# A change to a kernel

A Trainium2 kernel in Tile for eight cores. Each change is traced through the code before it is run; then its result is given, and at the end why.

## The inputs

From the reference program:

~~~python
D_MODEL = 1024
BATCH = 1
SEQ = 256
DEPTH = 2
EPS = 1e-6
SB_HEADS = 8
SB_HEAD_DIM = D_MODEL // 16
SB_WIDTH = SB_HEADS * SB_HEAD_DIM
SB_BLOCK = 128
GLA_HEADS = 4
GLA_DV = D_MODEL // 8
GLA_DK = GLA_DV // 2
GLA_KW = GLA_HEADS * GLA_DK
GLA_VW = GLA_HEADS * GLA_DV
GLA_GATE_RANK = 16
GLA_GATE_NORM = 16.0
GLA_CHUNK = 64
AB_SPLITS = [SB_WIDTH, 2 * SB_WIDTH, 3 * SB_WIDTH,
             3 * SB_WIDTH + GLA_KW, 3 * SB_WIDTH + 2 * GLA_KW,
             3 * SB_WIDTH + 2 * GLA_KW + GLA_VW,
             3 * SB_WIDTH + 2 * GLA_KW + 2 * GLA_VW]
AB_IN = 3 * SB_WIDTH + 2 * GLA_KW + 2 * GLA_VW + GLA_GATE_RANK
AB_MIX = SB_WIDTH + GLA_VW
SGU_WIDTH = 2 * D_MODEL
SGU_GROUPS = 8
SGU_GROUP_DIM = SGU_WIDTH // SGU_GROUPS
SGU_CHUNK = 128
PEER_HEADS = 8
PEER_TOPK = 16
N_KEYS = 128
N_EXPERTS = N_KEYS * N_KEYS
PEER_QDIM = 256
PEER_QHALF = PEER_QDIM // 2
PEER_TOKEN_BLOCK = 128
kernel_name = "hybrid_sb_gla_sgu_peer"
_drawn_inputs = setup_float32
def setup_float32(seed: int = 0) -> dict:
    key = jax.random.key(0)
    ks = jax.random.split(key, 20)
    n_even = (DEPTH + 1) // 2
    n_odd = DEPTH // 2
    nrm = jax.random.normal
    f32 = jnp.float32
    return {
        "x": nrm(ks[0], (BATCH, SEQ, D_MODEL), f32),
        "norm_mix": 1.0 + 0.02 * nrm(ks[1], (DEPTH, D_MODEL), f32),
        "norm_ffn": 1.0 + 0.02 * nrm(ks[2], (DEPTH, D_MODEL), f32),
        "ab_w_in": nrm(ks[3], (n_even, D_MODEL, AB_IN), f32) * D_MODEL ** -0.5,
        "ab_w_alpha2": nrm(ks[4], (n_even, GLA_GATE_RANK, GLA_KW), f32) * GLA_GATE_RANK ** -0.5,
        "ab_b_alpha2": 0.1 * nrm(ks[5], (n_even, GLA_KW), f32),
        "ab_gla_norm": 1.0 + 0.02 * nrm(ks[6], (n_even, GLA_VW), f32),
        "ab_w_out": nrm(ks[7], (n_even, AB_MIX, D_MODEL), f32) * AB_MIX ** -0.5,
        "c_w_in": nrm(ks[8], (n_odd, D_MODEL, 2 * SGU_WIDTH), f32) * D_MODEL ** -0.5,
        "c_v_norm": 1.0 + 0.02 * nrm(ks[9], (n_odd, SGU_WIDTH), f32),
        "c_w_spatial": nrm(ks[10], (n_odd, SGU_GROUPS, SGU_CHUNK, SGU_CHUNK), f32) * SGU_CHUNK ** -0.5,
        "c_b_spatial": 1.0 + 0.02 * nrm(ks[11], (n_odd, SGU_GROUPS, SGU_CHUNK), f32),
        "c_w_out": nrm(ks[12], (n_odd, SGU_WIDTH, D_MODEL), f32) * SGU_WIDTH ** -0.5,
        "peer_w_q": nrm(ks[13], (DEPTH, D_MODEL, PEER_HEADS * PEER_QDIM), f32) * D_MODEL ** -0.5,
        "peer_subkeys": nrm(ks[14], (DEPTH, PEER_HEADS, 2, N_KEYS, PEER_QHALF), f32) * PEER_QHALF ** -0.5,
        "peer_u": nrm(ks[15], (DEPTH, N_EXPERTS, D_MODEL), f32) * D_MODEL ** -0.5,
        "peer_v": nrm(ks[16], (DEPTH, N_EXPERTS, D_MODEL), f32) * PEER_HEADS ** -0.5,
        "final_norm": 1.0 + 0.02 * nrm(ks[17], (D_MODEL,), f32),
    }
def setup_float32(seed=0):
    import zlib
    import numpy as np
    out = dict(_drawn_inputs(seed))
    spreads = {}
    factors = {}
    for name, (base, spread) in spreads.items():
        noise = np.random.default_rng([zlib.crc32(name.encode()), seed]).standard_normal(out[name].shape)
        drawn = base * np.exp(spread * noise) if base else spread * noise
        out[name] = __import__('jax').numpy.asarray(drawn.astype(out[name].dtype))
    for name, factor in factors.items():
        out[name] = (out[name] * factor).astype(out[name].dtype)
    return out
def setup_inputs():
    return {k: jnp.asarray(v).astype(jnp.bfloat16) for k, v in setup_float32(0).items()}
~~~

## The kernel

This version passes the check below. Parts that the changes do not touch are left out, as marked.

~~~python
import concourse.bass as bass
import concourse.tile as tile
from concourse import mybir
ALL = ("core_a", "core_b", "hbm")
F32 = mybir.dt.float32
BF = mybir.dt.bfloat16
U16 = mybir.dt.uint16
U32 = mybir.dt.uint32
I32 = mybir.dt.int32
AF = mybir.ActivationFunctionType
OP = mybir.AluOpType
AX = mybir.AxisListType
GROUPS = [list(range(8))]
EPS = 1e-6
NEG = -3.0e38
def input_shard_spec():
    quad = ("core_a", "core_b")
    return {
        "peer_w_q": (None, None, ALL),
        "peer_subkeys": (None, ALL, None, None, None),
        "peer_u": (None, ALL, None),
        "peer_v": (None, ALL, None),
# ... lines 23 to 30 left out
    }
U8MASK = 0xFFFFFF80
PMASK = 0xFFFFFF00
FR = mybir.dt.float32r
def kernel(tc, ins, outs):
# ... lines 36 to 39 left out
    with ExitStack() as ctx:
        cp = ctx.enter_context(tc.sbuf_pool(name="const", bufs=1))
        wk = ctx.enter_context(tc.sbuf_pool(name="work", bufs=1))
        big = ctx.enter_context(tc.sbuf_pool(name="big", bufs=36))
        ps = ctx.enter_context(tc.psum_pool(name="ps", bufs=4))
        pt = ctx.enter_context(tc.psum_pool(name="pt", bufs=2))
        py = ctx.enter_context(tc.psum_pool(name="py", bufs=2))
        ctx.enter_context(tc.manual_schedule(engines={mybir.EngineType.SP, mybir.EngineType.PE}))
        def psum(shape, dt=F32):
            return ps.tile(shape, dt, name="pg")
        def warm(n):
            t = py.tile([128, 128], F32, name="yp")
            for _ in range(n):
                nc.tensor.matmul(t[:], lhsT=ident[:], rhs=ident[:], start=True, stop=True)
        def lnexp():
            nc.scalar.preload_act_table_set("natural_log_exp_and_others")
        gst = cp.tile([40, 128], BF, name="gst")
        nc.scalar.dma_start(out=gst[0:16, :], in_=ins["norm_mix"].rearrange("l (j c) -> (l j) c", c=128))
        nc.scalar.dma_start(out=gst[16:32, :], in_=ins["norm_ffn"].rearrange("l (j c) -> (l j) c", c=128))
        nc.scalar.dma_start(out=gst[32:40, :], in_=ins["final_norm"].rearrange("(j c) -> j c", c=128))
        xt = wk.tile([128, 2, 1024], BF, name="yrecv")
# ... lines 61 to 63 left out
        winb = wk.tile([128, 8, 576], BF, name="winb")
        win = cp.tile([128, 8, 576], FR, name="win")
# ... lines 66 to 84 left out
        xot = cp.tile([128, 2, 128], BF, name="xot")
        nc.sync.dma_start(out=xot[:], in_=xsrc[:, :, bass.ds(pid * 128, 128)])
        wal = cp.tile([16, 64], BF, name="wal")
        nc.sync.dma_start(out=wal[:], in_=ins["ab_w_alpha2"][0])
        vec = cp.tile([128, 4], BF, name="vec")
        nc.vector.memset(vec[:], 0.0)
        with nc.allow_non_contiguous_dma(reason="small column vectors"):
            nc.sync.dma_start(out=vec[64:128, 0:1], in_=ins["ab_b_alpha2"].rearrange("o c -> c o"))
            nc.sync.dma_start(out=vec[64:128, 1:2], in_=ins["ab_gla_norm"].rearrange("o c -> c o"))
            nc.sync.dma_start(out=vec[:, 2:4], in_=ins["c_v_norm"].rearrange("o (k c) -> c (o k)", c=128))
        wo = cp.tile([128, 8, 128], BF, name="wo")
# ... lines 96 to 98 left out
        def load_u(l, rng):
            for i in rng:
                t = big.tile([128, 1024], BF, name="b")
                nc.sync.dma_start(out=t[:], in_=ins["peer_u"][l, i * 128:(i + 1) * 128, :])
                uraw[l][i] = t
        def load_v(l, rng):
            for i in rng:
                t = big.tile([128, 1024], BF, name="b")
                nc.sync.dma_start(out=t[:], in_=ins["peer_v"][l, i * 128:(i + 1) * 128, :])
                vt[l][i] = t
        def flip_u(l, rng, act_only=False):
            for i in rng:
                tp = pt.tile([128, 1024], BF, name="tr")
                for j in range(8):
                    nc.tensor.transpose(tp[:, j * 128:(j + 1) * 128], uraw[l][i][:, j * 128:(j + 1) * 128], ident[:])
                t = big.tile([128, 8, 128], BF, name="b")
                if i % 3 and not act_only:
                    nc.vector.tensor_copy(t[:], tp[:].rearrange("p (j e) -> p j e", j=8))
                else:
                    nc.scalar.activation(t[:], tp[:].rearrange("p (j e) -> p j e", j=8), AF.Copy)
                uT[l][i] = t
        def hold_loads(ap):
            t = wk.tile([1, 8], ap.dtype, name="hold", bufs=4)
            nc.sync.dma_start(out=t[:], in_=ap)
        def load_route(l):
            sk = wk.tile([128, 2, 128], BF, name="sk")
            nc.sync.dma_start(out=sk[:], in_=ins["peer_subkeys"][l, 0].rearrange("h n d -> n h d"))
            wqb = wk.tile([128, 8, 256], BF, name="wqb")
            nc.sync.dma_start(out=wqb[:], in_=ins["peer_w_q"][l].rearrange("(j p) c -> p j c", p=128))
            return sk, wqb
        raw0 = load_route(0)
        load_u(0, range(9))
        cwb = wk.tile([128, 8, 512], BF, name="winb")
        ident = cp.tile([128, 128], BF, name="ident")
# ... lines 133 to 135 left out
        ones = cp.tile([128, 128], BF, name="ones")
        nc.vector.memset(ones[:], 1.0)
        onesr = cp.tile([128, 128], FR, name="onesr")
        nc.vector.tensor_copy(onesr[:], ones[:])
        onesd = cp.tile([128, 128], BF, name="onesd")
        nc.vector.memset(onesd[:], 1.0 / 1024.0)
        onesv = cp.tile([128, 128], BF, name="onesv")
        nc.vector.memset(onesv[:], 1.0 / 128.0)
        tri = cp.tile([128, 128], BF, name="tri")
        nc.gpsimd.affine_select(out=tri[:], in_=ones[:], compare_op=OP.is_ge, fill=0.0, base=0,
                                pattern=[[-1, 128]], channel_multiplier=1)
        negm = cp.tile([128, 384], BF, name="negm")
# ... lines 148 to 151 left out
        biasm = cp.tile([128, 128], BF, name="biasm")
# ... lines 153 to 155 left out
        cmf = cp.tile([128, 128], BF, name="cmf")
# ... lines 157 to 159 left out
        cmask = cp.tile([128, 2, 128], U16, name="cmask")
        for i in range(2):
            nc.vector.tensor_copy(cmask[:, i], cmf[:])
        epst = cp.tile([128, 1], F32, name="epst")
        nc.vector.memset(epst[:], EPS)
        scT = wk.tile([128, 2, 128], BF, name="scT")
        nc.vector.memset(scT[:], 0.0)
        k2 = wk.tile([128, 3, 64], BF, name="k2")
        nc.vector.memset(k2[:], 0.0)
        gp = pt.tile([128, 1024], BF, name="tr")
        nc.tensor.transpose(gp[:, 0:40], gst[:], ident[0:40, 0:40])
        gains = cp.tile([128, 40], F32, name="gains")
        nc.vector.tensor_copy(gains[:], gp[:, 0:40])
        vecf = cp.tile([128, 4], F32, name="vecf")
        nc.vector.tensor_copy(vecf[:], vec[:])
        def rstd_from(dst, src, scale):
            nc.scalar.activation(dst, src, AF.Ln, bias=epst[0:dst.shape[0], 0:1], scale=scale)
            nc.scalar.activation(dst, dst, AF.Exp, scale=-0.5)
        def rsqrt_small(ms, scale):
            m = wk.tile([128, 2], F32, name="nm", bufs=2)
            mh = wk.tile([128, 2], F32, name="nh", bufs=2)
            y = wk.tile([128, 2], F32, name="ny", bufs=2)
            t = wk.tile([128, 2], F32, name="nt", bufs=2)
            nc.vector.tensor_scalar(m[:], ms, scale, EPS, OP.mult, OP.add)
            nc.vector.tensor_scalar(mh[:], ms, -0.5 * scale, -0.5 * EPS, OP.mult, OP.add)
            nc.vector.tensor_scalar(t[:].bitcast(U32), m[:].bitcast(U32), 1, None, OP.logical_shift_right)
            nc.vector.tensor_scalar(y[:].bitcast(U32), t[:].bitcast(U32), -1.0, float(0x5F3759DF), OP.mult, OP.add)
            for _ in range(3):
                for c in range(2):
                    q = slice(c, c + 1)
                    nc.vector.scalar_tensor_tensor(t[:, q], y[:, q], mh[:, q], y[:, q], OP.mult, OP.mult)
                for c in range(2):
                    q = slice(c, c + 1)
                    nc.vector.scalar_tensor_tensor(y[:, q], t[:, q], 1.5, y[:, q], OP.add, OP.mult)
            return y
        ss = wk.tile([128, 2], F32, name="ss")
        ta = wk.tile([128, 4, 256], F32, name="o1")
        tb = wk.tile([128, 4, 256], F32, name="o2")
        td = wk.tile([128, 4, 256], F32, name="sq")
        te = wk.tile([128, 1024], F32, name="ws", bufs=2)
# ... lines 200 to 207 left out
        junk = wk.tile([128, 1024], BF, name="ws", bufs=2)
        rs0 = wk.tile([128, 2], F32, name="rs0")
        xg = wk.tile([128, 8, 258], FR, name="xall")[:, :, 0:256]
        nc.scalar.activation(junk[:], xt[:, 0], AF.Square, accum_out=ss[:, 0:1])
        junk2 = wk.tile([128, 1024], BF, name="wr", bufs=2)
        nc.vector.scalar_tensor_tensor(junk2[:], xt[:, 1], 1.0, xt[:, 1], OP.mult, OP.mult, accum_out=ss[:, 1:2])
        rstd_from(rs0[:], ss[:], 1.0 / 1024.0)
        for i in range(2):
            tp = pt.tile([128, 1024], BF, name="tr")
# ... lines 217 to 220 left out
        diag = wk.tile([128, 2, 128], FR, name="diag")
        for i in range(2):
            nc.vector.tensor_scalar(diag[:, i], ident[:], rs0[:, i:i + 1], None, OP.mult)
        rbp = py.tile([128, 256], F32, name="yp")
        nc.tensor.matmul(rbp[:], lhsT=onesr[:], rhs=diag[:].rearrange("p i t -> p (i t)"), start=True, stop=True)
        rb0 = wk.tile([128, 256], F32, name="rstd")
        nc.scalar.activation(rb0[:], rbp[:], AF.Copy)
        xo_ps = pt.tile([128, 1024], BF, name="tr")
        for i in range(2):
            nc.tensor.transpose(xo_ps[:, i * 128:(i + 1) * 128], xot[:, i], ident[:])
        xpay = cp.tile([128, 258], FR, name="xown")
        xown = xpay[:, 0:256]
        nc.vector.tensor_copy(xown, xo_ps[:, 0:256])
        for k, (o, n, s) in enumerate(pieces):
            if k % 2:
                nc.gpsimd.tensor_copy(win[:, :, o:o + n], winb[:, :, o:o + n])
            else:
                nc.scalar.activation(win[:, :, o:o + n], winb[:, :, o:o + n], AF.Copy)
        def proj(m):
            p = psum([128, 256])
            for j in range(8):
                nc.tensor.matmul(p[:], lhsT=win[:, j, m * 128:(m + 1) * 128], rhs=xg[:, j, :], start=j == 0, stop=j == 7)
            return p
        H = slice(64, 128)
        qT = wk.tile([128, 256], BF, name="qT")
        kT = wk.tile([128, 256], BF, name="kT")
        alr = wk.tile([16, 256], BF, name="alr")
        vtok = wk.tile([128, 2, 192], BF, name="vtok")
# ... lines 249 to 251 left out
        laps = pt.tile([128, 256], F32, name="tr")
# ... lines 253 to 279 left out
        nls = wk.tile([128, 384], BF, name="nls")
# ... lines 281 to 284 left out
        k2p = pt.tile([128, 1024], BF, name="tr")
# ... lines 286 to 295 left out
        kvp = py.tile([128, 3, 128], F32, name="yp")
        for c in range(3):
            nc.tensor.matmul(kvp[H, c], lhsT=k2[:, c], rhs=vtok[:, c // 2, 64:192], start=True, stop=True)
        Sb = wk.tile([128, 3, 128], BF, name="Sb")
# ... lines 300 to 313 left out
        at = wk.tile([128, 384], BF, name="at")
        nc.scalar.activation(at[:], sp[:], AF.Exp)
        mixT = wk.tile([128, 256], BF, name="mixT")
# ... lines 317 to 323 left out
        osq = wk.tile([128, 256], BF, name="osq")
        nc.scalar.activation(osq[:], og[:], AF.Square)
        osb = py.tile([128, 256], F32, name="yp")
        nc.tensor.matmul(osb[0:64, :], lhsT=vtok[:, 0, 0:64], rhs=at[:, 0:256], start=True, stop=False)
        nc.tensor.matmul(osb[0:64, 128:256], lhsT=vtok[:, 1, 0:64], rhs=at[:, 256:384], start=False, stop=True)
        msq = pt.tile([128, 256], F32, name="tr")
# ... lines 330 to 341 left out
        def allgather(dst, src, pattern="R p f -> S p R f"):
            with tc.collective(replica_groups=GROUPS, shared_outs=[dst], sems=1) as cc:
                (recv,) = cc.sems
                inc = cc.remote_dma_broadcast_einops(dst, src, remote_sem=recv, repeat=pattern)
                cc.wait_inc(recv, inc, acquire=[dst])
        def alltoall(dst, src, pattern="R p S f -> S p R f"):
            with tc.collective(replica_groups=GROUPS, shared_outs=[dst], sems=1) as cc:
                (recv,) = cc.sems
                inc = cc.remote_dma_broadcast_einops(dst, src, remote_sem=recv, rearrange=pattern)
                cc.wait_inc(recv, inc, acquire=[dst])
        def share():
            sqo = wk.tile([128, 256], BF, name="sqo")
            nc.scalar.activation(sqo[:], xown, AF.Square)
            mt = py.tile([128, 2], F32, name="yp")
            for i in range(2):
                nc.tensor.matmul(mt[:, i:i + 1], lhsT=sqo[:, i * 128:(i + 1) * 128], rhs=onesd[:, 0:1], start=True, stop=True)
            nc.vector.tensor_copy(xpay[:, 256:258].bitcast(F32), mt[:])
            xall = wk.tile([128, 8, 258], FR, name="xall")
            allgather(xall[:], xpay[:])
            return xall
        def stats(xall):
            ms = wk.tile([128, 2], F32, name="ms")
            nc.vector.tensor_reduce(ms[:], xall[:, :, 256:258].bitcast(F32).rearrange("p r i -> p i r"), AX.X, OP.add)
            rt = rsqrt_small(ms[:], 1.0)
            diag = wk.tile([128, 2, 128], FR, name="diag")
            for i in range(2):
                nc.vector.tensor_scalar(diag[:, i], ident[:], rt[:, i:i + 1], None, OP.mult)
            return rt, diag
        def spread(diag):
            rbp = py.tile([128, 256], F32, name="yp")
            nc.tensor.matmul(rbp[:], lhsT=onesr[:], rhs=diag[:].rearrange("p i t -> p (i t)"), start=True, stop=True)
            return rbp
        mixall = wk.tile([128, 8, 256], BF, name="hT")
        allgather(mixall[:], mixT[:])
        flip_u(0, range(3))
        op_ = psum([128, 256])
        for r in range(8):
            nc.tensor.matmul(op_[:], lhsT=wo[:, r], rhs=mixall[:, r], start=r == 0, stop=r == 7)
        nc.vector.tensor_tensor(xown, xown, op_[:], OP.add)
        iota = cp.tile([128, 128], U32, name="iota")
        nc.gpsimd.iota(iota[:], pattern=[[1, 128]], base=0, channel_multiplier=0)
        code = cp.tile([128, 112], U32, name="code")
        nc.gpsimd.iota(code[:, 0:64], pattern=[[1, 64]], base=0, channel_multiplier=0)
        nc.gpsimd.iota(code[:, 64:112], pattern=[[16, 12], [1, 4]], base=64, channel_multiplier=0)
        iota16 = cp.tile([128, 16, 16], BF, name="iota16")
        nc.gpsimd.iota(iota16[:], pattern=[[1, 16], [0, 16]], base=0, channel_multiplier=0,
                       allow_small_or_imprecise_dtypes=True)
        iotar = cp.tile([128, 128, 8], BF, name="iotar")
        nc.gpsimd.iota(iotar[:], pattern=[[1, 128], [0, 8]], base=0, channel_multiplier=0,
                       allow_small_or_imprecise_dtypes=True)
        def route_weights(l, raw):
            sk, wqb = raw
            tp = pt.tile([128, 1024], BF, name="tr")
            for h in range(2):
                nc.tensor.transpose(tp[:, h * 128:(h + 1) * 128], sk[:, h], ident[:])
            skT = wk.tile([128, 256], FR, name="skT")
            nc.vector.tensor_copy(skT[:], tp[:, 0:256])
            wq = wk.tile([128, 8, 256], FR, name="wq")
            for j in range(8):
                nc.scalar.activation(wq[:, j], wqb[:, j], AF.Copy, scale=gains[:, 16 + 8 * l + j:17 + 8 * l + j])
            return skT, wq
        def peer(l, xall, skT, wq, mid=None, fill=None, on_sel=None, on_y=None):
            rt, diag = stats(xall)
            xgb = wk.tile([128, 3, 256], BF, name="ysend")
            nc.gpsimd.tensor_tensor(xgb[:], xall[:, 5:8, 0:256],
                                    gains[:, 21 + 8 * l:24 + 8 * l].unsqueeze(2).to_broadcast([128, 3, 256]), OP.mult)
            qp = psum([128, 2, 256])
            qb = wk.tile([128, 2, 256], FR, name="qb")
# ... lines 410 to 413 left out
            rbp = spread(diag)
            rb = wk.tile([128, 256], F32, name="rstd")
            nc.scalar.activation(rb[:], rbp[:], AF.Copy)
            h = wk.tile([128, 8, 256], BF, name="hT")
            nc.gpsimd.tensor_tensor(h[:, 5:8], xgb[:], rb[:].unsqueeze(1).to_broadcast([128, 3, 256]), OP.mult)
            for j in range(5):
                nc.vector.scalar_tensor_tensor(h[:, j], xall[:, j, 0:256], gains[:, 16 + 8 * l + j:17 + 8 * l + j], rbp[:],
                                               OP.mult, OP.mult)
            emb = wk.tile([128, 2, 2, 128], F32, name="o1")
            val = wk.tile([128, 2, 2, 16], F32, name="val")
            rep = wk.tile([128, 2, 2, 128], F32, name="o2")
# ... lines 425 to 432 left out
            if l == 0:
                flip_u(0, (9, 10), act_only=True)
            A = wk.tile([128, 16, 256], BF, name="A")
            def act(i):
                p = psum([128, 2, 256])
                for k in range(2):
                    for j in range(8):
                        nc.tensor.matmul(p[:, k], lhsT=uT[l][i + k][:, j], rhs=h[:, j], start=j == 0, stop=j == 7)
                nc.scalar.activation(A[:, i:i + 2], p[:], AF.Gelu)
            cand = wk.tile([128, 2, 112], F32, name="ws", bufs=2)
            crep = wk.tile([128, 2, 112], F32, name="ws", bufs=2)
            best = wk.tile([128, 2, 16], F32, name="best")
            sel = wk.tile([128, 2, 3, 16], BF, name="sel")
            nb = wk.tile([128, 2], F32, name="nb")
            es = wk.tile([128, 2], F32, name="es")
            ex = wk.tile([128, 2, 16], F32, name="ex")
            den = wk.tile([128, 2, 16], F32, name="den")
            rth = wk.tile([128, 2], F32, name="rth")
            ab = wk.tile([128, 2, 2, 16], U32, name="ab")
            fi = wk.tile([128, 2, 2, 16], U32, name="fi")
            abf = wk.tile([128, 2, 2, 16], BF, name="abf")
            fif = wk.tile([128, 2, 2, 16], BF, name="fif")
            dec = wk.tile([128, 4, 16, 16], BF, name="sq")
# ... lines 456 to 502 left out
            for i in (0, 2, 4, 6):
                act(i)
                if l == 0 and i < 6:
                    flip_u(0, ((11, 12), (13, 14), (15,))[i // 2], act_only=True)
            if l == 1:
                act(8)
            tp = pt.tile([128, 1024], BF, name="tr")
# ... lines 510 to 512 left out
            ssend = wk.tile([16, 8, 3, 32], BF, name="ssend")
            nc.vector.tensor_copy(ssend[:], tp[0:16, 0:768].rearrange("p (v s t) -> p s v t", v=3, s=8))
            rsel = wk.tile([128, 3, 32], BF, name="rsel")
# ... lines 516 to 518 left out
            if l == 0:
                act(8)
# ... lines 521 to 524 left out
            for hf in range(2):
                o1 = wk.tile([128, 2, 128, 8], BF, name="o1")
                o2 = wk.tile([128, 2, 128, 8], BF, name="o2")
                for e in range(2):
                    t8 = slice(hf * 16 + e * 8, hf * 16 + e * 8 + 8)
                    def bcast(v):
                        return rsel[:, v, t8].unsqueeze(1).to_broadcast([128, 128, 8])
                    nc.vector.tensor_tensor(o2[:, e], iotar[:], bcast(1), OP.is_equal)
                    nc.vector.tensor_tensor(o1[:, e], iotar[:], bcast(0), OP.is_equal)
                    nc.vector.tensor_tensor(o1[:, e], o1[:, e], bcast(2), OP.mult)
                ws = wk.tile([128, 8, 16, 16], BF, name="ws", bufs=2)
# ... lines 536 to 540 left out
                wr = wk.tile([128, 8, 16, 16], BF, name="wr", bufs=2)
# ... lines 542 to 547 left out
            ysend = wk.tile([128, 2, 8, 128], BF, name="ysend")
            yr = wk.tile([128, 2, 8, 128], BF, name="yrecv")
            xv = xown.rearrange("p (r h t) -> p h r t", r=8, h=2)
            for hf in range(2):
# ... lines 552 to 555 left out
                for d4 in range(2):
                    yp = py.tile([128, 4, 128], F32, name="yp")
# ... lines 558 to 575 left out
        xall = share()
        flip_u(0, range(3, 9))
        cw = cp.tile([128, 8, 512], FR, name="win")
        cwo = cp.tile([128, 16, 128], BF, name="cwo")
        wsp = cp.tile([128, 128], BF, name="wsp")
        bsp = cp.tile([128, 128], BF, name="bsp")
        wspT = cp.tile([128, 128], BF, name="wspT")
        csrc = ins["c_w_in"][0].rearrange("(j p) c -> p j c", p=128)
        hold_loads(mixall[0:1, 0, 0:8])
# ... lines 585 to 588 left out
        def late_v0(rsel):
            hold_loads(rsel[0:1, 0, 0:8])
            load_v(0, range(12, 16))
            nc.sync.dma_start(out=wsp[:], in_=ins["c_w_spatial"][0, 0])
            nc.sync.dma_start(out=bsp[:], in_=ins["c_b_spatial"][0].to_broadcast([128, 128]))
            nc.sync.dma_start(out=cwb[:, :, 256:512], in_=csrc[:, :, bass.ds(pid * 256 + 2048, 256)])
            nc.sync.dma_start(out=cwb[:, :, 0:256], in_=csrc[:, :, bass.ds(pid * 256, 256)])
        def late_u1(yr):
            hold_loads(yr[0:1, 0, 0, 0:8])
            load_u(1, range(8, 16))
        nxt = {}
        def prep_c(last):
            hold_loads(last[0:1, 0, 0, 0:8])
            nxt["raw"] = load_route(1)
            nc.sync.dma_start(out=cwo[:], in_=ins["c_w_out"][0].rearrange("(k p) c -> p k c", p=128))
            load_u(1, range(8))
            for j in range(8):
                nc.scalar.activation(cw[:, j, 256:512], cwb[:, j, 256:512], AF.Copy, scale=gains[:, 8 + j:9 + j])
            for j in range(8):
                nc.scalar.activation(cw[:, j, 0:256], cwb[:, j, 0:256], AF.Copy, scale=gains[:, 8 + j:9 + j])
            tp = pt.tile([128, 1024], BF, name="tr")
            nc.tensor.transpose(tp[:, 0:128], wsp[:], ident[:])
            nc.vector.tensor_copy(wspT[:], tp[:, 0:128])
            nc.gpsimd.affine_select(out=wspT[:], in_=wspT[:], compare_op=OP.is_ge, fill=0.0, base=0,
                                    pattern=[[1, 128]], channel_multiplier=-1)
        peer(0, xall, *rw, mid=prep_c, fill=lambda: flip_u(1, range(3)), on_sel=late_v0, on_y=late_u1)
        xall = share()
        flip_u(1, range(3, 10))
        vps = psum([128, 2, 256])
# ... lines 618 to 620 left out
        rt, diag = stats(xall)
        ups = psum([128, 2, 256])
# ... lines 623 to 625 left out
        rbp = spread(diag)
        rb = wk.tile([128, 256], F32, name="rstd")
        nc.scalar.activation(rb[:], rbp[:], AF.Copy)
        vg = wk.tile([128, 2, 256], BF, name="vg")
        vsq = wk.tile([128, 2, 256], BF, name="qb")
        vss = wk.tile([128, 2], F32, name="vss")
        for i in range(2):
            nc.scalar.activation(vg[:, i], vps[:, i], AF.Gelu, scale=rt[:, i:i + 1])
        for i in range(2):
            nc.scalar.activation(vsq[:, i], vg[:, i], AF.Square, accum_out=vss[:, i:i + 1])
        vsa = wk.tile([128, 8, 2], F32, name="vsa")
        allgather(vsa[:], vss[:])
        flip_u(1, range(10, 14))
        un = wk.tile([128, 2, 256], F32, name="o1")
        nc.vector.tensor_tensor(un[:], ups[:], rb[:].unsqueeze(1).to_broadcast([128, 2, 256]), OP.mult)
        ug = wk.tile([128, 2, 256], BF, name="o2")
        nc.scalar.activation(ug[:], un[:], AF.Gelu)
        rv = wk.tile([128, 2], F32, name="rv")
        nc.vector.tensor_reduce(rv[:], vsa[:].rearrange("p r i -> p i r"), AX.X, OP.add)
        rv = rsqrt_small(rv[:], 1.0 / 2048.0)
        wn = wk.tile([128, 2, 128], BF, name="wn")
        for n in range(2):
            nc.vector.tensor_scalar(wn[:, n], wspT[:], rv[:, n:n + 1], None, OP.mult)
        mx = psum([128, 2, 256])
        for m in range(2):
            for n in range(2):
                nc.tensor.matmul(mx[:, m, n * 128:(n + 1) * 128], lhsT=vg[:, n, m * 128:(m + 1) * 128], rhs=wn[:, n],
                                 start=True, stop=True)
        zt = wk.tile([128, 2, 256], BF, name="zt")
        mf = wk.tile([128, 2, 256], F32, name="o1")
        for m in range(2):
            nc.vector.scalar_tensor_tensor(mf[:, m].rearrange("p (n t) -> p n t", n=2),
                                           mx[:, m].rearrange("p (n t) -> p n t", n=2), vecf[:, 2 + m:3 + m],
                                           bsp[:].unsqueeze(1).to_broadcast([128, 2, 128]), OP.mult, OP.add)
        nc.vector.tensor_tensor(zt[:], mf[:], ug[:], OP.mult)
        gfin = wk.tile([128, 1024], BF, name="winb")
        zall = wk.tile([128, 8, 512], BF, name="A")
        allgather(zall[:], zt[:].rearrange("p m t -> p (m t)"))
        rw = route_weights(1, nxt["raw"])
        flip_u(1, range(14, 16))
        op_ = psum([128, 256])
# ... lines 667 to 671 left out
        xall = share()
        warm(40)
        hold_loads(xall[0:1, 0, 0:8].bitcast(F32))
        load_v(1, range(12))
        def late_v1(rsel):
            hold_loads(rsel[0:1, 0, 0:8])
            load_v(1, range(12, 16))
            nc.sync.dma_start(out=gfin[:], in_=ins["final_norm"].rearrange("(o d) -> o d", o=1).to_broadcast([128, 1024]))
        peer(1, xall, *rw, on_sel=late_v1)
        xb = wk.tile([128, 256], BF, name="sqo")
        nc.vector.tensor_copy(xb[:], xown)
        xf = wk.tile([128, 8, 256], BF, name="hT")
        allgather(xf[:], xb[:])
        ot = wk.tile([128, 2, 1024], BF, name="yrecv")
        fs = wk.tile([128, 2], F32, name="fs")
        tps = []
        odst = out[0].rearrange("(i p) d -> p i d", p=128)
        for i in range(2):
            tp = pt.tile([128, 1024], BF, name="tr")
            for j in range(8):
                nc.tensor.transpose(tp[:, j * 128:(j + 1) * 128], xf[:, j, i * 128:(i + 1) * 128], ident[:])
            junk = wk.tile([128, 1024], BF, name="ws", bufs=2)
            nc.scalar.activation(junk[:], tp[:], AF.Square, accum_out=fs[:, i:i + 1])
            tps.append(tp)
        rf = rsqrt_small(fs[:], 1.0 / 1024.0)
        for i in range(2):
            nc.vector.scalar_tensor_tensor(ot[:, i], tps[i][:], rf[:, i:i + 1], gfin[:], OP.mult, OP.mult)
            nc.sync.dma_start(out=odst[:, i], in_=ot[:, i])
~~~

## The check

Each version is built for the chip and then run in the instruction-level simulator with its race detector on. The run must end, and the outputs must be finite and agree with the reference within bounds. A version can fail by a data race, a semaphore race, a deadlock, NaN or inf, wrong values, a read of memory that it has not written, or a refusal by the build. The simulator fills memory that was never written with NaN and refuses most reads of bytes that still belong to an earlier tile. Tile gives a tile its slot at its first write; tiles of one tag take their slots in the order in which the code first writes them, while other ready work may be reordered; a deadlock over slots is found when the kernel is built. The race detector takes semaphore waits and drains, with what follows from them, as order. Queue order serves between TensorE's matmuls and transposes, except in the row-tile case below; on another engine it does not order a compute instruction's write after an earlier compute instruction's read, whatever the distance. It also counts as data races, when nothing orders them, two engines on one PSUM bank and 32-partition quadrant, reads included; two matmuls from different row tiles of one tiling mode into one bank and quadrant; and two Pool instructions in which different Q7 cores both read or both write the same 16 partitions, the cores being counted from each operand's start partition. A wait on an engine's compute instruction covers its earlier compute instructions. Most reads of SBUF or PSUM bytes last written under another tensor's name are refused, padding included.

## Change 1, to the kernel above

~~~diff
--- before.py
+++ after.py
@@ -28,6 +28,7 @@
         "ab_w_alpha2": (None, None, quad),
         "ab_b_alpha2": (None, quad),
         "ab_gla_norm": (None, ALL),
+        "final_norm": (ALL,),
     }
 U8MASK = 0xFFFFFF80
 PMASK = 0xFFFFFF00
@@ -53,10 +54,9 @@
                 nc.tensor.matmul(t[:], lhsT=ident[:], rhs=ident[:], start=True, stop=True)
         def lnexp():
             nc.scalar.preload_act_table_set("natural_log_exp_and_others")
-        gst = cp.tile([40, 128], BF, name="gst")
+        gst = cp.tile([32, 128], BF, name="gst")
         nc.scalar.dma_start(out=gst[0:16, :], in_=ins["norm_mix"].rearrange("l (j c) -> (l j) c", c=128))
         nc.scalar.dma_start(out=gst[16:32, :], in_=ins["norm_ffn"].rearrange("l (j c) -> (l j) c", c=128))
-        nc.scalar.dma_start(out=gst[32:40, :], in_=ins["final_norm"].rearrange("(j c) -> j c", c=128))
         xt = wk.tile([128, 2, 1024], BF, name="yrecv")
         xsrc = ins["x"][0].rearrange("(i p) d -> p i d", p=128)
         for i in range(2):
@@ -86,12 +86,12 @@
         nc.sync.dma_start(out=xot[:], in_=xsrc[:, :, bass.ds(pid * 128, 128)])
         wal = cp.tile([16, 64], BF, name="wal")
         nc.sync.dma_start(out=wal[:], in_=ins["ab_w_alpha2"][0])
-        vec = cp.tile([128, 4], BF, name="vec")
+        vec = cp.tile([128, 3], BF, name="vec")
         nc.vector.memset(vec[:], 0.0)
         with nc.allow_non_contiguous_dma(reason="small column vectors"):
             nc.sync.dma_start(out=vec[64:128, 0:1], in_=ins["ab_b_alpha2"].rearrange("o c -> c o"))
             nc.sync.dma_start(out=vec[64:128, 1:2], in_=ins["ab_gla_norm"].rearrange("o c -> c o"))
-            nc.sync.dma_start(out=vec[:, 2:4], in_=ins["c_v_norm"].rearrange("o (k c) -> c (o k)", c=128))
+            nc.sync.dma_start(out=vec[:, 2:3], in_=ins["final_norm"].rearrange("(c o) -> c o", o=1))
         wo = cp.tile([128, 8, 128], BF, name="wo")
         nc.sync.dma_start(out=wo[0:64], in_=ins["ab_w_out"][0, 0:512, :].rearrange("(r p) c -> p r c", p=64))
         nc.sync.dma_start(out=wo[64:128], in_=ins["ab_w_out"][0, 512:1024, :].rearrange("(r p) c -> p r c", p=64))
@@ -167,30 +167,17 @@
         k2 = wk.tile([128, 3, 64], BF, name="k2")
         nc.vector.memset(k2[:], 0.0)
         gp = pt.tile([128, 1024], BF, name="tr")
-        nc.tensor.transpose(gp[:, 0:40], gst[:], ident[0:40, 0:40])
-        gains = cp.tile([128, 40], F32, name="gains")
-        nc.vector.tensor_copy(gains[:], gp[:, 0:40])
-        vecf = cp.tile([128, 4], F32, name="vecf")
+        nc.tensor.transpose(gp[:, 0:32], gst[:], ident[0:32, 0:32])
+        gains = cp.tile([128, 32], F32, name="gains")
+        nc.vector.tensor_copy(gains[:], gp[:, 0:32])
+        vecf = cp.tile([128, 3], F32, name="vecf")
         nc.vector.tensor_copy(vecf[:], vec[:])
         def rstd_from(dst, src, scale):
             nc.scalar.activation(dst, src, AF.Ln, bias=epst[0:dst.shape[0], 0:1], scale=scale)
             nc.scalar.activation(dst, dst, AF.Exp, scale=-0.5)
-        def rsqrt_small(ms, scale):
-            m = wk.tile([128, 2], F32, name="nm", bufs=2)
-            mh = wk.tile([128, 2], F32, name="nh", bufs=2)
+        def rstd_small(ms, scale):
             y = wk.tile([128, 2], F32, name="ny", bufs=2)
-            t = wk.tile([128, 2], F32, name="nt", bufs=2)
-            nc.vector.tensor_scalar(m[:], ms, scale, EPS, OP.mult, OP.add)
-            nc.vector.tensor_scalar(mh[:], ms, -0.5 * scale, -0.5 * EPS, OP.mult, OP.add)
-            nc.vector.tensor_scalar(t[:].bitcast(U32), m[:].bitcast(U32), 1, None, OP.logical_shift_right)
-            nc.vector.tensor_scalar(y[:].bitcast(U32), t[:].bitcast(U32), -1.0, float(0x5F3759DF), OP.mult, OP.add)
-            for _ in range(3):
-                for c in range(2):
-                    q = slice(c, c + 1)
-                    nc.vector.scalar_tensor_tensor(t[:, q], y[:, q], mh[:, q], y[:, q], OP.mult, OP.mult)
-                for c in range(2):
-                    q = slice(c, c + 1)
-                    nc.vector.scalar_tensor_tensor(y[:, q], t[:, q], 1.5, y[:, q], OP.add, OP.mult)
+            rstd_from(y[:], ms, scale)
             return y
         ss = wk.tile([128, 2], F32, name="ss")
         ta = wk.tile([128, 4, 256], F32, name="o1")
@@ -218,6 +205,8 @@
                 nc.tensor.transpose(tp[:, j * 128:(j + 1) * 128], xt[:, i, j * 128:(j + 1) * 128], ident[:])
             nc.vector.tensor_tensor(xg[:, :, i * 128:(i + 1) * 128], tp[:].rearrange("p (j t) -> p j t", j=8),
                                     gains[:, 0:8].unsqueeze(2).to_broadcast([128, 8, 128]), OP.mult)
+            if i == 0:
+                warm(16)
         diag = wk.tile([128, 2, 128], FR, name="diag")
         for i in range(2):
             nc.vector.tensor_scalar(diag[:, i], ident[:], rs0[:, i:i + 1], None, OP.mult)
@@ -225,12 +214,6 @@
         nc.tensor.matmul(rbp[:], lhsT=onesr[:], rhs=diag[:].rearrange("p i t -> p (i t)"), start=True, stop=True)
         rb0 = wk.tile([128, 256], F32, name="rstd")
         nc.scalar.activation(rb0[:], rbp[:], AF.Copy)
-        xo_ps = pt.tile([128, 1024], BF, name="tr")
-        for i in range(2):
-            nc.tensor.transpose(xo_ps[:, i * 128:(i + 1) * 128], xot[:, i], ident[:])
-        xpay = cp.tile([128, 258], FR, name="xown")
-        xown = xpay[:, 0:256]
-        nc.vector.tensor_copy(xown, xo_ps[:, 0:256])
         for k, (o, n, s) in enumerate(pieces):
             if k % 2:
                 nc.gpsimd.tensor_copy(win[:, :, o:o + n], winb[:, :, o:o + n])
@@ -313,7 +296,7 @@
         nc.tensor.matmul(sp[:, 256:384], lhsT=ident[:], rhs=biasm[:], start=False, stop=True)
         at = wk.tile([128, 384], BF, name="at")
         nc.scalar.activation(at[:], sp[:], AF.Exp)
-        mixT = wk.tile([128, 256], BF, name="mixT")
+        mixT = wk.tile([128, 256], FR, name="mixT")
         og = psum([128, 256])
         for i in range(2):
             nc.tensor.matmul(og[:, i * 128:(i + 1) * 128], lhsT=vtok[:, i, 64:192], rhs=scT[:, i], start=True, stop=False)
@@ -339,6 +322,8 @@
         nc.vector.scalar_tensor_tensor(eg[H], og[H], vecf[H, 1:2], eg[H], OP.mult, OP.mult)
         nc.vector.tensor_tensor(mixT[H], eg[H], rg[H], OP.mult)
         nc.scalar.activation(mixT[0:64], osb[0:64], AF.Copy)
+        wor = wk.tile([128, 8, 128], FR, name="ysend")
+        nc.gpsimd.tensor_copy(wor[:], wo[:])
         def allgather(dst, src, pattern="R p f -> S p R f"):
             with tc.collective(replica_groups=GROUPS, shared_outs=[dst], sems=1) as cc:
                 (recv,) = cc.sems
@@ -351,7 +336,9 @@
                 cc.wait_inc(recv, inc, acquire=[dst])
         def share():
             sqo = wk.tile([128, 256], BF, name="sqo")
-            nc.scalar.activation(sqo[:], xown, AF.Square)
+            with tc.manual_schedule(engines={mybir.EngineType.Activation}):
+                nc.scalar.activation(sqo[:], xown, AF.Square)
+                lnexp()
             mt = py.tile([128, 2], F32, name="yp")
             for i in range(2):
                 nc.tensor.matmul(mt[:, i:i + 1], lhsT=sqo[:, i * 128:(i + 1) * 128], rhs=onesd[:, 0:1], start=True, stop=True)
@@ -362,7 +349,7 @@
         def stats(xall):
             ms = wk.tile([128, 2], F32, name="ms")
             nc.vector.tensor_reduce(ms[:], xall[:, :, 256:258].bitcast(F32).rearrange("p r i -> p i r"), AX.X, OP.add)
-            rt = rsqrt_small(ms[:], 1.0)
+            rt = rstd_small(ms[:], 1.0)
             diag = wk.tile([128, 2, 128], FR, name="diag")
             for i in range(2):
                 nc.vector.tensor_scalar(diag[:, i], ident[:], rt[:, i:i + 1], None, OP.mult)
@@ -371,12 +358,18 @@
             rbp = py.tile([128, 256], F32, name="yp")
             nc.tensor.matmul(rbp[:], lhsT=onesr[:], rhs=diag[:].rearrange("p i t -> p (i t)"), start=True, stop=True)
             return rbp
-        mixall = wk.tile([128, 8, 256], BF, name="hT")
+        mixall = wk.tile([128, 8, 256], FR, name="A")
         allgather(mixall[:], mixT[:])
+        xo_ps = pt.tile([128, 1024], BF, name="tr")
+        for i in range(2):
+            nc.tensor.transpose(xo_ps[:, i * 128:(i + 1) * 128], xot[:, i], ident[:])
+        xpay = cp.tile([128, 258], FR, name="xown")
+        xown = xpay[:, 0:256]
+        nc.vector.tensor_copy(xown, xo_ps[:, 0:256])
         flip_u(0, range(3))
         op_ = psum([128, 256])
         for r in range(8):
-            nc.tensor.matmul(op_[:], lhsT=wo[:, r], rhs=mixall[:, r], start=r == 0, stop=r == 7)
+            nc.tensor.matmul(op_[:], lhsT=wor[:, r], rhs=mixall[:, r], start=r == 0, stop=r == 7)
         nc.vector.tensor_tensor(xown, xown, op_[:], OP.add)
         iota = cp.tile([128, 128], U32, name="iota")
         nc.gpsimd.iota(iota[:], pattern=[[1, 128]], base=0, channel_multiplier=0)
@@ -402,22 +395,25 @@
             return skT, wq
         def peer(l, xall, skT, wq, mid=None, fill=None, on_sel=None, on_y=None):
             rt, diag = stats(xall)
-            xgb = wk.tile([128, 3, 256], BF, name="ysend")
-            nc.gpsimd.tensor_tensor(xgb[:], xall[:, 5:8, 0:256],
-                                    gains[:, 21 + 8 * l:24 + 8 * l].unsqueeze(2).to_broadcast([128, 3, 256]), OP.mult)
+            xgb = wk.tile([128, 4, 256], F32, name="ysend")
             qp = psum([128, 2, 256])
             qb = wk.tile([128, 2, 256], FR, name="qb")
             for f in range(2):
                 for j in range(8):
                     nc.tensor.matmul(qp[:, f], lhsT=wq[:, j, f * 128:(f + 1) * 128], rhs=xall[:, j, 0:256], start=j == 0, stop=j == 7)
                 nc.scalar.activation(qb[:, f], qp[:, f], AF.Copy)
-            rbp = spread(diag)
+                if f == 0:
+                    rbp = spread(diag)
+            gc = 16 + 8 * l
             rb = wk.tile([128, 256], F32, name="rstd")
             nc.scalar.activation(rb[:], rbp[:], AF.Copy)
+            for j in range(4, 8):
+                nc.scalar.activation(xgb[:, j - 4], xall[:, j, 0:256], AF.Copy, scale=gains[:, gc + j:gc + j + 1])
             h = wk.tile([128, 8, 256], BF, name="hT")
-            nc.gpsimd.tensor_tensor(h[:, 5:8], xgb[:], rb[:].unsqueeze(1).to_broadcast([128, 3, 256]), OP.mult)
-            for j in range(5):
-                nc.vector.scalar_tensor_tensor(h[:, j], xall[:, j, 0:256], gains[:, 16 + 8 * l + j:17 + 8 * l + j], rbp[:],
+            for j in (4, 6):
+                nc.gpsimd.tensor_tensor(h[:, j:j + 2], xgb[:, j - 4:j - 2], rb[:].unsqueeze(1).to_broadcast([128, 2, 256]), OP.mult)
+            for j in range(4):
+                nc.vector.scalar_tensor_tensor(h[:, j], xall[:, j, 0:256], gains[:, gc + j:gc + j + 1], rbp[:],
                                                OP.mult, OP.mult)
             emb = wk.tile([128, 2, 2, 128], F32, name="o1")
             val = wk.tile([128, 2, 2, 16], F32, name="val")
@@ -431,7 +427,7 @@
                                                iota[:].unsqueeze(1).to_broadcast([128, 2, 128]),
                                                OP.bitwise_and, OP.bitwise_or)
             if l == 0:
-                flip_u(0, (9, 10), act_only=True)
+                flip_u(0, (7, 8), act_only=True)
             A = wk.tile([128, 16, 256], BF, name="A")
             def act(i):
                 p = psum([128, 2, 256])
@@ -502,10 +498,11 @@
                     nc.vector.tensor_reduce(sel[:, i, 0:2], dec[:, 2 * i:2 * i + 2].rearrange("p f c k -> p f k c"), AX.X, OP.add)
             for i in (0, 2, 4, 6):
                 act(i)
-                if l == 0 and i < 6:
-                    flip_u(0, ((11, 12), (13, 14), (15,))[i // 2], act_only=True)
-            if l == 1:
-                act(8)
+                if l == 0:
+                    flip_u(0, ((9,), (10,), (11,), (12, 13))[i // 2], act_only=True)
+            act(8)
+            if l == 0:
+                flip_u(0, (14, 15), act_only=True)
             tp = pt.tile([128, 1024], BF, name="tr")
             for i in range(2):
                 for v in range(3):
@@ -516,8 +513,6 @@
             alltoall(rsel[:].rearrange("p v t -> p (v t)"), ssend[:].rearrange("p s v t -> p s (v t)"), "R k S f -> S (R k) f")
             if on_sel is not None:
                 on_sel(rsel)
-            if l == 0:
-                act(8)
             act(10)
             act(12)
             Av = A[:].rearrange("p i (r h t) -> p h i r t", r=8, h=2)
@@ -574,14 +569,15 @@
                 nc.vector.tensor_tensor(xv[:, hf], xv[:, hf], yo[:].rearrange("p (r t) -> p r t", r=8), OP.add)
         rw = route_weights(0, raw0)
         xall = share()
-        flip_u(0, range(3, 9))
+        flip_u(0, range(3, 7))
         cw = cp.tile([128, 8, 512], FR, name="win")
         cwo = cp.tile([128, 16, 128], BF, name="cwo")
         wsp = cp.tile([128, 128], BF, name="wsp")
-        bsp = cp.tile([128, 128], BF, name="bsp")
+        bsp = cp.tile([1, 128], BF, name="bsp")
+        vnb = cp.tile([128, 256], BF, name="vnb")
         wspT = cp.tile([128, 128], BF, name="wspT")
         csrc = ins["c_w_in"][0].rearrange("(j p) c -> p j c", p=128)
-        hold_loads(mixall[0:1, 0, 0:8])
+        hold_loads(mixall[0:1, 0, 0:8].bitcast(F32))
         load_u(0, range(9, 12))
         hold_loads(xall[0:1, 0, 0:8].bitcast(F32))
         load_u(0, range(12, 16))
@@ -590,12 +586,13 @@
             hold_loads(rsel[0:1, 0, 0:8])
             load_v(0, range(12, 16))
             nc.sync.dma_start(out=wsp[:], in_=ins["c_w_spatial"][0, 0])
-            nc.sync.dma_start(out=bsp[:], in_=ins["c_b_spatial"][0].to_broadcast([128, 128]))
+            nc.sync.dma_start(out=bsp[:], in_=ins["c_b_spatial"][0, 0:1, :])
+            nc.sync.dma_start(out=vnb[:], in_=ins["c_v_norm"][0:1, :].to_broadcast([128, 256]))
             nc.sync.dma_start(out=cwb[:, :, 256:512], in_=csrc[:, :, bass.ds(pid * 256 + 2048, 256)])
             nc.sync.dma_start(out=cwb[:, :, 0:256], in_=csrc[:, :, bass.ds(pid * 256, 256)])
         def late_u1(yr):
             hold_loads(yr[0:1, 0, 0, 0:8])
-            load_u(1, range(8, 16))
+            load_u(1, range(8, 12))
         nxt = {}
         def prep_c(last):
             hold_loads(last[0:1, 0, 0, 0:8])
@@ -613,7 +610,9 @@
                                     pattern=[[1, 128]], channel_multiplier=-1)
         peer(0, xall, *rw, mid=prep_c, fill=lambda: flip_u(1, range(3)), on_sel=late_v0, on_y=late_u1)
         xall = share()
-        flip_u(1, range(3, 10))
+        hold_loads(xall[0:1, 0, 0:8].bitcast(F32))
+        load_u(1, range(12, 16))
+        flip_u(1, range(3, 7))
         vps = psum([128, 2, 256])
         for i in range(2):
             for j in range(8):
@@ -626,43 +625,42 @@
         rbp = spread(diag)
         rb = wk.tile([128, 256], F32, name="rstd")
         nc.scalar.activation(rb[:], rbp[:], AF.Copy)
+        vf = wk.tile([128, 2, 256], F32, name="ysend")
         vg = wk.tile([128, 2, 256], BF, name="vg")
-        vsq = wk.tile([128, 2, 256], BF, name="qb")
+        vsq = wk.tile([128, 2, 256], F32, name="qb")
         vss = wk.tile([128, 2], F32, name="vss")
-        for i in range(2):
-            nc.scalar.activation(vg[:, i], vps[:, i], AF.Gelu, scale=rt[:, i:i + 1])
-        for i in range(2):
-            nc.scalar.activation(vsq[:, i], vg[:, i], AF.Square, accum_out=vss[:, i:i + 1])
-        vsa = wk.tile([128, 8, 2], F32, name="vsa")
-        allgather(vsa[:], vss[:])
-        flip_u(1, range(10, 14))
         un = wk.tile([128, 2, 256], F32, name="o1")
-        nc.vector.tensor_tensor(un[:], ups[:], rb[:].unsqueeze(1).to_broadcast([128, 2, 256]), OP.mult)
         ug = wk.tile([128, 2, 256], BF, name="o2")
-        nc.scalar.activation(ug[:], un[:], AF.Gelu)
+        with tc.manual_schedule(engines={mybir.EngineType.Activation}):
+            for i in range(2):
+                nc.scalar.activation(vf[:, i], vps[:, i], AF.Gelu, scale=rt[:, i:i + 1])
+            nc.scalar.activation(vsq[:, 1], vf[:, 1], AF.Square, accum_out=vss[:, 1:2])
+            nc.vector.scalar_tensor_tensor(vsq[:, 0], vf[:, 0], 1.0, vf[:, 0], OP.mult, OP.mult, accum_out=vss[:, 0:1])
+            vsa = wk.tile([128, 8, 2], F32, name="vsa")
+            allgather(vsa[:], vss[:])
+            nc.vector.tensor_tensor(un[:], ups[:], rb[:].unsqueeze(1).to_broadcast([128, 2, 256]), OP.mult)
+            nc.scalar.activation(ug[:], un[:], AF.Gelu)
+            lnexp()
+        nc.gpsimd.tensor_tensor(vg[:], vf[:], vnb[:].unsqueeze(1).to_broadcast([128, 2, 256]), OP.mult)
         rv = wk.tile([128, 2], F32, name="rv")
         nc.vector.tensor_reduce(rv[:], vsa[:].rearrange("p r i -> p i r"), AX.X, OP.add)
-        rv = rsqrt_small(rv[:], 1.0 / 2048.0)
+        rv = rstd_small(rv[:], 1.0 / 2048.0)
         wn = wk.tile([128, 2, 128], BF, name="wn")
         for n in range(2):
             nc.vector.tensor_scalar(wn[:, n], wspT[:], rv[:, n:n + 1], None, OP.mult)
         mx = psum([128, 2, 256])
         for m in range(2):
             for n in range(2):
-                nc.tensor.matmul(mx[:, m, n * 128:(n + 1) * 128], lhsT=vg[:, n, m * 128:(m + 1) * 128], rhs=wn[:, n],
-                                 start=True, stop=True)
+                t = slice(n * 128, (n + 1) * 128)
+                nc.tensor.matmul(mx[:, m, t], lhsT=vg[:, n, m * 128:(m + 1) * 128], rhs=wn[:, n], start=True, stop=False)
+                nc.tensor.matmul(mx[:, m, t], lhsT=ones[0:1, :], rhs=bsp[:], start=False, stop=True)
         zt = wk.tile([128, 2, 256], BF, name="zt")
-        mf = wk.tile([128, 2, 256], F32, name="o1")
         for m in range(2):
-            nc.vector.scalar_tensor_tensor(mf[:, m].rearrange("p (n t) -> p n t", n=2),
-                                           mx[:, m].rearrange("p (n t) -> p n t", n=2), vecf[:, 2 + m:3 + m],
-                                           bsp[:].unsqueeze(1).to_broadcast([128, 2, 128]), OP.mult, OP.add)
-        nc.vector.tensor_tensor(zt[:], mf[:], ug[:], OP.mult)
-        gfin = wk.tile([128, 1024], BF, name="winb")
+            nc.vector.tensor_tensor(zt[:, m], mx[:, m], ug[:, m], OP.mult)
         zall = wk.tile([128, 8, 512], BF, name="A")
         allgather(zall[:], zt[:].rearrange("p m t -> p (m t)"))
         rw = route_weights(1, nxt["raw"])
-        flip_u(1, range(14, 16))
+        flip_u(1, range(7, 12))
         op_ = psum([128, 256])
         for r in range(8):
             for m in range(2):
@@ -670,30 +668,37 @@
                                  start=r + m == 0, stop=r * 2 + m == 15)
         nc.vector.tensor_tensor(xown, xown, op_[:], OP.add)
         xall = share()
-        warm(40)
+        flip_u(1, range(12, 16))
         hold_loads(xall[0:1, 0, 0:8].bitcast(F32))
         load_v(1, range(12))
         def late_v1(rsel):
             hold_loads(rsel[0:1, 0, 0:8])
             load_v(1, range(12, 16))
-            nc.sync.dma_start(out=gfin[:], in_=ins["final_norm"].rearrange("(o d) -> o d", o=1).to_broadcast([128, 1024]))
         peer(1, xall, *rw, on_sel=late_v1)
-        xb = wk.tile([128, 256], BF, name="sqo")
-        nc.vector.tensor_copy(xb[:], xown)
-        xf = wk.tile([128, 8, 256], BF, name="hT")
+        xb = wk.tile([128, 130], F32, name="xb")
+        sqo = wk.tile([128, 256], BF, name="sqo")
+        with tc.manual_schedule(engines={mybir.EngineType.Activation}):
+            nc.scalar.activation(sqo[:], xown, AF.Square)
+            lnexp()
+        nc.vector.tensor_scalar(xb[:, 0:128].bitcast(BF), xown, vecf[:, 2:3], None, OP.mult)
+        mt = py.tile([128, 2], F32, name="yp")
+        for i in range(2):
+            nc.tensor.matmul(mt[:, i:i + 1], lhsT=sqo[:, i * 128:(i + 1) * 128], rhs=onesd[:, 0:1], start=True, stop=True)
+        nc.vector.tensor_copy(xb[:, 128:130], mt[:])
+        xf = wk.tile([128, 8, 130], F32, name="A")
         allgather(xf[:], xb[:])
+        warm(30)
+        ms = wk.tile([128, 2], F32, name="ms")
+        nc.vector.tensor_reduce(ms[:], xf[:, :, 128:130].rearrange("p r i -> p i r"), AX.X, OP.add)
+        rf = rstd_small(ms[:], 1.0)
         ot = wk.tile([128, 2, 1024], BF, name="yrecv")
-        fs = wk.tile([128, 2], F32, name="fs")
-        tps = []
         odst = out[0].rearrange("(i p) d -> p i d", p=128)
-        for i in range(2):
+        for i in (1, 0):
             tp = pt.tile([128, 1024], BF, name="tr")
             for j in range(8):
-                nc.tensor.transpose(tp[:, j * 128:(j + 1) * 128], xf[:, j, i * 128:(i + 1) * 128], ident[:])
-            junk = wk.tile([128, 1024], BF, name="ws", bufs=2)
-            nc.scalar.activation(junk[:], tp[:], AF.Square, accum_out=fs[:, i:i + 1])
-            tps.append(tp)
-        rf = rsqrt_small(fs[:], 1.0 / 1024.0)
-        for i in range(2):
-            nc.vector.scalar_tensor_tensor(ot[:, i], tps[i][:], rf[:, i:i + 1], gfin[:], OP.mult, OP.mult)
+                nc.tensor.transpose(tp[:, j * 128:(j + 1) * 128], xf[:, j, i * 64:(i + 1) * 64].bitcast(BF), ident[:])
+            if i:
+                nc.scalar.activation(ot[:, i], tp[:], AF.Copy, scale=rf[:, i:i + 1])
+            else:
+                nc.vector.tensor_scalar(ot[:, i], tp[:], rf[:, i:i + 1], None, OP.mult)
             nc.sync.dma_start(out=odst[:, i], in_=ot[:, i])
~~~

### Trace

1. Hunks in order.
- `input_shard_spec`: `final_norm` becomes sharded eight ways.
- `gst` shrinks to 32 rows; the final_norm load goes.
- `vec` is 3 columns; column 2 is final_norm.
- `gains` [128,32], `vecf` [128,3]; `rsqrt_small` becomes `rstd_small` (ScalarE Ln, Exp).
- `warm(16)` inside the x loop (tag `yp`).
- `xo_ps`, `xpay`, `xown` move behind the mixall allgather (tag `tr`).
- `mixT` is FR; `wor` FR in tag `ysend`; `mixall` FR in tag `A`.
- `share` gets an inner manual_schedule for Activation and `lnexp()`.
- `peer`: `xgb` [128,4,256] F32 on ScalarE, `spread` between the two qp groups, h split 4/4, flips and `act(8)` reordered.
- Loads of `bsp` [1,128] and `vnb` [128,256]; U1 loads split 8..11 and 12..15; flips moved.
- SGU: `vf` F32 in `ysend`, `vsq` F32 in `qb`, Pool multiply to `vg`, bias by a K=1 matmul.
- Tail: `xb` [128,130] F32, `xf` in tag `A`, statistics through the gather, scaling by `rf`.

2. Shapes after sharding. 1024/8 = 128, so `"(c o) -> c o"` with o=1 gives [128,1] into `vec[:, 2:3]`. The removed whole-vector uses were `gst[32:40]` and `gfin`; both are gone from the printed lines. Part of input_shard_spec is unseen, but the old `c (o k)` view into two columns shows c_v_norm is 256 per core, so `[0:1, :]` broadcast to [128,256] fits. `bsp` takes a [1,128] row of the same source as before.

3. Does any index pass the smaller `gains`? The largest is `gains[:, gc + j]` at l=1, j=7: 16+8+7 = 31. In the SGU `gains[:, 8 + j]` reaches 15. Both lie within 32. `vecf[:, 2 + m]` is removed; column 2 is read only at the tail as the final gain. `vec` is memset over all three columns first, so rows 0 to 63 of columns 0 and 1 are written.

4. `rstd_small`. `rstd_from(y[:], ms, scale)` issues Ln(scale*ms+eps), then Exp(-0.5·) in place. The bias is `epst[0:128, 0:1]`, written by memset. Values: (mean+eps)^-0.5, what Newton's steps approximated. The 1/2048 case passes scale as an immediate. Tag `ny` has two slots; results are rt(0), rt(SGU), rv, rt(1), rf. rv takes the second slot after rt(0)'s slot went to neither live reader: slots alternate, rt(1) follows rt(SGU)'s last reader, the Gelus, which precede. No blocked slot.

5. FR path for mixall. `wor[:]` is written by Pool from `wo` (BF to FR, SBUF to SBUF, 128 partitions, start 0). Writers of `mixT`: VectorE to rows 64..127, ScalarE to rows 0..63, so all 128 rows are covered before the allgather. Both matmul operands are FR, as for `win` and `xg`. `mixall` is 8*256*4 = 8192 B and `A` is 16*256*2 = 8192 B, so the slot does not grow. `wor` is 8*128*4 = 4096 B, as is `ysend`, and `xgb` 4*256*4 = 4096 B.

6. Do these tag orders block? `A`: mixall, A(0), zall, A(1), xf. mixall's readers are eight op_ matmuls and the hold DMA; both precede act(0)'s Gelu without needing it. `ysend`: wor, xgb, ysend, vf, xgb, ysend. Each tile's last reader (op_ matmul, Pool h, send, Pool vg) is upstream of the next first write. xf is written remotely, after the peers' slot is released through the collective, the arrangement zall already has in the same tag. No cycle.

7. `xown` moved. Its first use is now `nc.vector.tensor_tensor(xown, xown, op_[:])`, after `nc.vector.tensor_copy(xown, xo_ps[:, 0:256])`. `share` looks the name up when called, later. `xpay[:, 256:258]` is written inside `share` before the gather. Every byte sent is written.

8. `warm(16)` after the i=0 transposes. `ident` exists; t takes a `yp` slot, 512 B in its own bank, released after its last matmul. `rbp` takes the other. VectorE reading `tp` is in a `tr` bank, so no bank is shared.

9. `spread` between f=0 and f=1. PE order: eight qp matmuls, rbp, eight more. rbp needs `diag`, which needs rt from Ln and Exp on ScalarE; those need only `ms` from xall. `qb[:,0]`'s copy needs the first eight matmuls, which precede rbp. Whichever ScalarE work runs first can finish, so nothing closes a ring.

10. h coverage. Pool: j=4 reads `xgb[:, 0:2]` and writes h 4,5; j=6 reads 2:4 and writes 6,7. VectorE writes 0..3. All eight are written. rb and xgb are SBUF, so Pool touches no PSUM. ScalarE and VectorE both read rbp's bank; Tile serializes these two engines' same-bank accesses of one tensor.

11. Flips of layer 0: 0..2, 3..6, then (7,8), then 9, 10, 11, (12,13), (14,15). act(0) to act(4) use T0..T5; act(6) T6,T7; act(8) T8,T9, the latter flipped after act(0). act(10) onward follows flip 15. Each uT exists when indexed; a missing one would fail at build.

12. `big` slots, 36. U0 0..8 (9), T0..2, T3..6, U0 9..15 make 23 first writes; line 588 is unseen, but 12 V tiles would make 35. Freed by then: U0..U6. T7 and T8 are writes 36 and 37, with seven slots available. Each further flip frees a raw tile. Layer 1: prep_c's U0..7, T0..2, U8..11 on top of 16 V is at most 31 with frees. U12..15 come after the hold on xall and before T3 in tag order; T3's copy is scheduled behind DMAs that wait for xall, and xall's senders lie before those flips on PE. Flips 7..11 need U7..11, loaded; flips 12..15 follow their loads. Open question closed: no wait points backward.

13. SGU block. Activation order: two Gelus, Square of block 1, Gelu of un, table preload. un needs ups and rb; ups is PE work before the block. VectorE's square of `vf[:, 0]` writes `vsq[:, 0]` and `vss[:, 0:1]`, disjoint from ScalarE's halves, so both columns are written before `allgather(vsa[:], vss[:])`. Squares are of the ungained value, as before.

14. Gain and bias. Old: mx*gain+bias with channel on partitions. New: `vg = vf * vnb`, channel on the free axis, local index 0..255 in the same order. Then `lhsT=ones[0:1, :]`, `rhs=bsp[:]`, K=1, adds bsp[t] to all channels. Flags: start, then stop, per (m,n). The Trainium skill's PSUM page says a first_mm clears bits over the whole bank, not data; each pair is complete before the next start, so n=1's start harms no open sum. K=1 lands on one row tile only, behind a full-array matmul in TensorE order. `mx[:, m] * ug` has a single PSUM input.

15. Tail. `xb[:, 0:128].bitcast(BF)` holds 256 BF values, `xb[:, 128:130]` the means; 130 F32 in all, every one written. `xf[:, j, i*64:(i+1)*64].bitcast(BF)` is 128 tokens of block i. The transpose gives tokens by channel block j. The gain is applied before the gather, `rf` after, per token partition; `sqo` is squared before the gain. `onesd` supplies 1/1024, so scale 1.0 is right. i=1 goes to ScalarE, i=0 to VectorE, in separate banks.

16. Space: `mixT` +512 B, `vnb` +512 B, `xb` about 544 B, less the removed small tiles; small growth, no total needed. `mixall...bitcast(F32)` keeps the hold DMA free of a cast.

17. Weighing. No fault was found. The riskiest new access is the `A`-tag reuse by the remotely written mixall and xf; the line that closes it is `cc.wait_inc(recv, inc, acquire=[dst])` with `shared_outs=[dst]`. The residual doubt is the inner manual_schedule around a collective, whose builder behaviour the printed lines do not show. The version is forecast to pass.

Verdict before the run: it passes the check (chance of passing: 83 in 100).

### Result

The version passed the check.

## Why change 1 passed

A near version produced NaN or inf:

~~~text
concourse.bass_interp.WorkerFailure: Worker process crashed during simulation: 3 (exit code 1), 4 (exit code 1)
Worker 3 raised bass_rust.NonfiniteError: xb_2440 has 2 nan elements, 0.006009615384615385%
(The other workers' errors are in this exception's `raised`, and on stderr.)
~~~

From that version to this one:

~~~diff
--- before.py
+++ after.py
@@ -676,19 +676,19 @@
             load_v(1, range(12, 16))
         peer(1, xall, *rw, on_sel=late_v1)
-        xb = wk.tile([128, 260], BF, name="xb")
+        xb = wk.tile([128, 130], F32, name="xb")
         sqo = wk.tile([128, 256], BF, name="sqo")
         with tc.manual_schedule(engines={mybir.EngineType.Activation}):
             nc.scalar.activation(sqo[:], xown, AF.Square)
             lnexp()
-        nc.vector.tensor_scalar(xb[:, 0:256], xown, vecf[:, 2:3], None, OP.mult)
+        nc.vector.tensor_scalar(xb[:, 0:128].bitcast(BF), xown, vecf[:, 2:3], None, OP.mult)
         mt = py.tile([128, 2], F32, name="yp")
         for i in range(2):
             nc.tensor.matmul(mt[:, i:i + 1], lhsT=sqo[:, i * 128:(i + 1) * 128], rhs=onesd[:, 0:1], start=True, stop=True)
-        nc.vector.tensor_copy(xb[:, 256:260].bitcast(F32), mt[:])
-        xf = wk.tile([128, 8, 260], BF, name="A")
+        nc.vector.tensor_copy(xb[:, 128:130], mt[:])
+        xf = wk.tile([128, 8, 130], F32, name="A")
         allgather(xf[:], xb[:])
         warm(30)
         ms = wk.tile([128, 2], F32, name="ms")
-        nc.vector.tensor_reduce(ms[:], xf[:, :, 256:260].bitcast(F32).rearrange("p r i -> p i r"), AX.X, OP.add)
+        nc.vector.tensor_reduce(ms[:], xf[:, :, 128:130].rearrange("p r i -> p i r"), AX.X, OP.add)
         rf = rstd_small(ms[:], 1.0)
         ot = wk.tile([128, 2, 1024], BF, name="yrecv")
@@ -697,5 +697,5 @@
             tp = pt.tile([128, 1024], BF, name="tr")
             for j in range(8):
-                nc.tensor.transpose(tp[:, j * 128:(j + 1) * 128], xf[:, j, i * 128:(i + 1) * 128], ident[:])
+                nc.tensor.transpose(tp[:, j * 128:(j + 1) * 128], xf[:, j, i * 64:(i + 1) * 64].bitcast(BF), ident[:])
             if i:
                 nc.scalar.activation(ot[:, i], tp[:], AF.Copy, scale=rf[:, i:i + 1])
~~~

The near version broke in the tail payload, where 256 BF values and two F32 means share one tile that is gathered whole. `xb = wk.tile([128, 130], F32, name="xb")` keeps it right.

In the near version the tile was `[128, 260], BF`, and the means went in through `xb[:, 256:260].bitcast(F32)`. The message counts 2 NaN elements, 0.006009615384615385%. That is 2/33280, and 128*260 = 33280, so the check viewed the tile as BF. Each F32 mean becomes two BF elements, and the low half is arbitrary mantissa bits. Some of those patterns have an all-ones exponent field and so read as NaN. The message names no column, but the lines that differ change only how the bytes are viewed. A NaN among the 256 BF values would have stopped the run at a later read, and an all-ones exponent in an upper half would still be NaN or inf in the F32 tile. The passing run shows neither, so the bad elements are low halves of the means.

In the passing tile the means are native F32. The packed BF pairs are now the reinterpreted data, but an F32 takes its exponent from its upper BF half. BF and F32 both have 8 exponent bits, so a pair of finite BF values cannot read as NaN or inf.

The deciding rule agrees with the message's count: where an operand read is checked for non-finite values, they are judged in the dtype of the view through which it is read, and `allgather(xf[:], xb[:])` reads `xb` with no bitcast, so as BF in the near version and as F32 in the passing one. The bytes and their readers are otherwise the same, so the near version's means would likely reach `tensor_reduce` intact on a chip (not run).

The trace in hindsight. The forecast was right. Step 15 came nearest: it established that `xb` is fully written and that the views line up, but it never asked how each dtype's bits read under the other, which is where the near version failed.

Step 4 is false in "rv takes the second slot": `rv` is the third of five `y` tiles in two slots, and rt(0) is released before rt(SGU), so it takes rt(0)'s slot, the first; its conclusion stands.

Step 12 miscounts "seven slots available": with 35 tiles written and seven freed, 28 of the 36 slots are held and eight are available; its conclusion stands. Step 12 also rested on a left-out line for the twelve V tiles, and step 13 on left-out `ups` matmuls. Step 6 took it as given that a remotely written slot is free on every peer. Step 17 names the `cc.wait_inc` line as what closes that reuse, but the wait holds this core's later accesses of `dst` until the pushes have landed; it does not show that the slot was free before they were sent. The pass settles these for the simulator, along with step 17's doubt about a collective inside the inner `manual_schedule`.

To carry over. When a change packs two dtypes into one gathered tile by bitcast, check how each part's bits read in the dtype of every view through which they are read, here the gather's unbitcast `xb[:]`: finite BF pairs stay finite as F32, while the low half of an F32 can read as a BF NaN.
